# A change to a kernel

A Trainium2 kernel in raw Bass. Each change is traced through the code before it is run; then its result is given, and at the end why.

## The inputs

From the reference program:

~~~python
D_MODEL = 1024
BATCH = 1
SEQ = 256
DEPTH = 2
DEC_BATCH = 8
DEC_SEQ = 8
PAST_LEN = 2048
PAGE_SIZE = 128
N_META = 16
MIX_WIDTH = D_MODEL
POOL_WIDTH = MIX_WIDTH // 2
CONV_WIDTH = MIX_WIDTH - POOL_WIDTH
POOL_WINDOWS = (2, 4, 8, 16)
N_POOL_GROUPS = len(POOL_WINDOWS)
POOL_GROUP = POOL_WIDTH // N_POOL_GROUPS
POOL_BUF = max(POOL_WINDOWS) - 1
CONV_KERNEL = 31
CONV_BUF = CONV_KERNEL - 1
IN_COLS = POOL_WIDTH + 2 * CONV_WIDTH
D_FF = ((8 * D_MODEL // 3 + 255) // 256) * 256
N_EXPERTS = 8
TOP_K = 2
EXPERT_FF = 7 * D_MODEL // 2
N_DENSE = (DEPTH + 1) // 2
N_MOE = DEPTH // 2
RMS_EPS = 1e-6
LN_EPS = 1e-5
kernel_name = 'hybrid_pool_conformer_conv_decoder_step'
_drawn_inputs = setup_inputs
def setup_inputs(seed: int = 0) -> dict:
    key = jax.random.key(seed)
    ks = jax.random.split(key, 24)
    f32 = jnp.float32
    def nrm(k, shape, scale):
        return jax.random.normal(k, shape, f32) * scale
    return {
        'x_prompt': nrm(ks[0], (BATCH, SEQ, D_MODEL), 1.0),
        'x_sample': nrm(ks[1], (DEC_BATCH, DEC_SEQ, D_MODEL), 1.0),
        'state_pool': nrm(ks[2], (DEPTH, DEC_BATCH, POOL_BUF, POOL_WIDTH), 1.0),
        'state_conv': nrm(ks[3], (DEPTH, DEC_BATCH, CONV_BUF, CONV_WIDTH), 0.5),
        'meta_tokens': nrm(ks[4], (N_META, D_MODEL), 1.0),
        'norm1_g': 1.0 + nrm(ks[5], (DEPTH, D_MODEL), 0.02),
        'w_in': nrm(ks[6], (DEPTH, D_MODEL, IN_COLS), D_MODEL ** -0.5),
        'pool_w': nrm(ks[7], (DEPTH, N_POOL_GROUPS, POOL_GROUP, POOL_GROUP), POOL_GROUP ** -0.5),
        'pool_scale': 1.0 + nrm(ks[8], (DEPTH, POOL_WIDTH), 0.02),
        'conv_dw_w': nrm(ks[9], (DEPTH, CONV_KERNEL, CONV_WIDTH), CONV_KERNEL ** -0.5),
        'conv_dw_b': nrm(ks[10], (DEPTH, CONV_WIDTH), 0.02),
        'conv_ln_g': 1.0 + nrm(ks[11], (DEPTH, CONV_WIDTH), 0.02),
        'conv_ln_b': nrm(ks[12], (DEPTH, CONV_WIDTH), 0.02),
        'conv_pw_w': nrm(ks[13], (DEPTH, CONV_WIDTH, CONV_WIDTH), CONV_WIDTH ** -0.5),
        'w_out': nrm(ks[14], (DEPTH, MIX_WIDTH, D_MODEL), MIX_WIDTH ** -0.5),
        'norm2_g': 1.0 + nrm(ks[15], (DEPTH, D_MODEL), 0.02),
        'ffn_w_gate': nrm(ks[16], (N_DENSE, D_MODEL, D_FF), D_MODEL ** -0.5),
        'ffn_w_up': nrm(ks[17], (N_DENSE, D_MODEL, D_FF), D_MODEL ** -0.5),
        'ffn_w_down': nrm(ks[18], (N_DENSE, D_FF, D_MODEL), D_FF ** -0.5),
        'router_w': nrm(ks[19], (N_MOE, D_MODEL, N_EXPERTS), D_MODEL ** -0.5),
        'moe_w_gate': nrm(ks[20], (N_MOE, N_EXPERTS, D_MODEL, EXPERT_FF), D_MODEL ** -0.5),
        'moe_w_up': nrm(ks[21], (N_MOE, N_EXPERTS, D_MODEL, EXPERT_FF), D_MODEL ** -0.5),
        'moe_w_down': nrm(ks[22], (N_MOE, N_EXPERTS, EXPERT_FF, D_MODEL), EXPERT_FF ** -0.5),
        'final_norm_g': 1.0 + nrm(ks[23], (D_MODEL,), 0.02),
    }
def setup_inputs(seed=0):
    import zlib
    import numpy as np
    out = dict(_drawn_inputs(seed))
    spreads = {}
    factors = {}
    for name, (base, spread) in spreads.items():
        noise = np.random.default_rng([zlib.crc32(name.encode()), seed]).standard_normal(out[name].shape)
        drawn = base * np.exp(spread * noise) if base else spread * noise
        out[name] = jnp.asarray(drawn.astype(out[name].dtype))
    for name, factor in factors.items():
        out[name] = (out[name] * factor).astype(out[name].dtype)
    return out
~~~

## The kernel

This version passes the check below. Parts that the changes do not touch are left out, as marked.

~~~python
from contextlib import ExitStack
import concourse.bass as bass
from concourse import mybir
F32 = mybir.dt.float32
F32R = mybir.dt.float32r
I32 = mybir.dt.int32
U32 = mybir.dt.uint32
ALU = mybir.AluOpType
ACT = mybir.ActivationFunctionType
AX_X = mybir.AxisListType.X
ds = bass.ds
P = 128
MM_BANKS = 6
RAW = 6
SPLIT = 3
SLOT = 2048
RSQRT_SEED = float(0x5F3759DF)
def hybrid_trunk(nc, x_prompt, x_sample, state_pool, state_conv, meta_tokens, norm1_g, w_in, pool_w,
                 pool_scale, conv_dw_w, conv_dw_b, conv_ln_g, conv_ln_b, conv_pw_w, w_out, norm2_g,
                 ffn_w_gate, ffn_w_up, ffn_w_down, router_w, moe_w_gate, moe_w_up, moe_w_down,
                 final_norm_g, y_prompt, y_sample, pool_p, conv_p, pool_s, conv_s):
    D = x_prompt.shape[2]
    SEQ, META = x_prompt.shape[1], meta_tokens.shape[0]
    DB, DS = x_sample.shape[0], x_sample.shape[1]
    L = w_in.shape[0]
    PW = state_pool.shape[3]
    CW = state_conv.shape[3]
    PB, CB = state_pool.shape[2], state_conv.shape[2]
    TAPS = conv_dw_w.shape[1]
    FF = ffn_w_gate.shape[2]
    NE = router_w.shape[2]
    EF = moe_w_gate.shape[3]
    KD = D // P
    TP = META + SEQ
    T = TP + DB * DS
    TT = T // 3
    KC = CW // P
    NG = PW // P
    NFT = FF // P
    WINDOWS = [2 << g for g in range(NG)]
    assert (L, KD, KC, NG, T % 3) == (2, 8, 4, 4, 0) and TT <= P
    PSEG, CSEG = PB + TP, CB + TP
    PS1, CS1 = PB + DS, CB + DS
    PEXT, CEXT = PSEG + DB * PS1, CSEG + DB * CS1
    HB = DB // 2
    WIN_ORDER = [2, 4, 3, 5, 0, 1]
    PE_TILES, DVE_TILE = (0, 2, 3), 1
    Y_ORDER = (1, 0, 2, 3)
    DIAG_TAPS = SLOT // P
    PE_TAPS = (TAPS, TAPS, TAPS - 6)
    DIAG_PARTS = [[(0, DIAG_TAPS), (DIAG_TAPS, n)] for n in PE_TAPS]
    N_DIAG = 2 * len(PE_TILES)
    S_DIAG, S_POOL_W, S_PW, S_OUT = 6, 6 + N_DIAG, 8 + N_DIAG, [(9 if i else 7) + N_DIAG + max(i - 1, 0) for i in range(4)]
    MIX_SLOTS = 12 + N_DIAG
    DOWN_PARTS = [[6, 6, 5, 5], [6, 6, 5, 5], [8, 8, 6], [8, 8, 6]]
    FFN_BASE = MIX_SLOTS
    N_GU = 2 * (FF // 256)
    DOWN_BASE = FFN_BASE + N_GU
    MIX_BASE = [0, DOWN_BASE + sum(len(x) for x in DOWN_PARTS)]
    MOE_BASE = MIX_BASE[1] + MIX_SLOTS
    NJ = EF // 512
    ES = 6 * NJ
    assert ES % RAW == 0
    NSEL = NE + 6
    def gate_slot(j):
        return 0 if j == 0 else 6 * j - 2
    def up_slot(j):
        return gate_slot(j) + 2
    def down_slot(j):
        return 6 * j + 8 if j < NJ - 1 else 6 * j + 4
    HALF_DONE = (5, KD - 1)
    GROUP = {}
    def plan(*names):
        for name in names:
            GROUP[name] = len(GROUP)
# ... lines 76 to 90 left out
    N_GROUPS = len(GROUP)
    with ExitStack() as ctx:
        def sem(name):
            return ctx.enter_context(nc.semaphore(name))
        def sb(name, shape, dt=F32, at=ctx):
            return at.enter_context(nc.sbuf_tensor(name, shape, dt))
# ... lines 97 to 102 left out
        before = sb("before", [P, P])
# ... lines 104 to 111 left out
        NG1, NG2, PSC, DWB, LNG, LNB = (0, KD), (16, KD), (32, NG), (40, KC), (48, KC), (56, KC)
        def col(l, which, k):
            c = which[0] + l * which[1] + k
            return params[:, c:c + 1]
        def tap(l, c, j):
            at = 64 + (l * KC + c) * TAPS + j
            return params[:, at:at + 1]
# ... lines 119 to 128 left out
        m_hi = sb("m_hi", [P, KD, T], F32R, mixer)
        m_lo = sb("m_lo", [P, KD, T], F32R, mixer)
# ... lines 131 to 179 left out
        POS = sb("POS", [TT, 3, NSEL], F32, moe)
        GT = sb("GT", [TT, 3, NSEL], F32, moe)
# ... lines 182 to 192 left out
        ps = ctx.enter_context(nc.psum_tensor("ps", [P, 8, 512], F32))
        SUM_BANK, TOKEN_SUMS = ps[:, 6, 0:T], ps[0:TT, 7, 0:3]
        G_, U_, T_, X0, X1, X2 = (ps[:, i, :] for i in (0, 1, 2, 5, 6, 7))
        D_ = ps[:, 3:5, :]
        landed = [sem(f"landed{i}") for i in range(RAW)]
        hi_done, lo_done, w_used = sem("hi_done"), sem("lo_done"), sem("w_used")
        mm_done, evac = sem("mm_done"), sem("evac")
# ... lines 200 to 206 left out
        m_hi_done = sem("m_hi_done")
        e_hi_done, e_lo_done, y_ready = sem("e_hi_done"), sem("e_lo_done"), sem("y_ready")
# ... lines 209 to 214 left out
        rw_landed, conv_step = sem("rw_landed"), sem("conv_step")
# ... lines 216 to 231 left out
        def h_group(i, k):
            return GROUP[[("x", k), ("wout", 0, k), ("down", k)][i]] + 1
        def token_pieces():
            out = []
            for name, start, n in (("meta", 0, META), ("prompt", META, SEQ), ("sample", TP, DB * DS)):
                at = start
                while at < start + n:
                    m = min(start + n, (at // TT + 1) * TT) - at
                    out.append((at // TT, at % TT, m, name, at - start))
                    at += m
            return out
        PIECES = token_pieces()
        SRC = {"meta": meta_tokens, "prompt": x_prompt[0], "sample": x_sample.rearrange("a b d -> (a b) d")}
        DST = {"prompt": y_prompt[0], "sample": y_sample.rearrange("a b d -> (a b) d")}
        def samples(ap):
            return ap.rearrange("p (b t) -> p b t", b=DB)
        def state_dsts(l):
            return [(pool_s[l].rearrange("b r d -> (b r) d"), DB * PB),
                    (conv_s[l, 0:HB].rearrange("b r d -> (b r) d"), DB * PB),
                    (conv_s[l, HB:DB].rearrange("b r d -> (b r) d"), DB * PB),
                    (pool_p[l, 0], PB), (conv_p[l, 0], CB)]
        SUMS = {name: i for i, name in enumerate(
            [("norm", 0), ("spread norm", 0), ("mean", 0), ("var", 0), ("spread var", 0), ("norm", 1),
             ("norm", 2), ("spread norm", 2), ("mean", 1), ("var", 1), ("spread var", 1)])}
        def raw_slot(i):
            return raw[:, i % RAW, :]
        def blk(w, k0, nk, c0, nc_):
            return w[k0 * P:(k0 + nk) * P, c0:c0 + nc_].rearrange("(k p) n -> p k n", p=P), nk, nc_
# ... lines 260 to 278 left out
        SLOTS = dense_slots()
        assert len(SLOTS) == MOE_BASE
        def slot_size(n):
            return SLOTS[n][1] * SLOTS[n][2]
        def is_diag(n):
            return n < MOE_BASE and isinstance(SLOTS[n][0], tuple)
        def loads(n):
            return 16 * sum(not is_diag(m) for m in range(n % RAW, n + 1, RAW))
        DIAG = {MIX_BASE[l] + S_DIAG + k: (l, k) for l in range(L) for k in range(N_DIAG)}
# ... lines 288 to 313 left out
        DENSE_USED, W_BASE = dense_used()
        PASS_USED = [None] * ES
# ... lines 316 to 319 left out
        W_PASS = PASS_USED.count(None)
        N_W = 0
# ... lines 322 to 325 left out
        def wait_used_dense(eng, n):
            s, v = DENSE_USED[n]
            eng.wait_ge(s, v)
        def wait_used_pass(eng, p, i):
            s, per, v = PASS_USED[i % ES]
            if i < 0:
                v -= per
            eng.wait_ge(s, p * per + v)
        def parts(n, size=SLOT):
            return raw[:, n % RAW, 0:size], w_hi[:, n % SPLIT, 0:size], w_lo[:, n % SPLIT, 0:size]
# ... lines 336 to 354 left out
        def split_lo_dense(dve, n):
            r, hi, lo = parts(n, slot_size(n))
            if is_diag(n):
                dve.wait_ge(lo_done, n)
                dve.sem_inc(lo_done, 1)
                return
            dve.wait_ge(hi_done, n + 1)
            nc.vector.tensor_tensor(lo, r, hi.bitcast(F32), ALU.subtract).then_inc(lo_done, 1)
        def split_hi_pass(act, p, i):
            n = MOE_BASE + i
            r, hi, _ = parts(n)
            act.wait_ge(landed[n % RAW], p * (16 * ES // RAW) + loads(n))
            wait_used_pass(act, p, i - SPLIT)
            nc.scalar.activation(hi, r, ACT.Copy).then_inc(hi_done, 1)
        def split_lo_pass(dve, p, i):
            r, hi, lo = parts(MOE_BASE + i)
            dve.wait_ge(hi_done, p * ES + (MOE_BASE + i + 1))
            nc.vector.tensor_tensor(lo, r, hi.bitcast(F32), ALU.subtract).then_inc(lo_done, 1)
        block = ctx.enter_context(nc.Block())
        @block.sync
        def _(sp):
            def reuse(n):
                sp.wait_ge(lo_done, n - RAW + 1)
# ... lines 378 to 425 left out
            def link(ins):
                step[0] += 1
                ins.then_inc(pool_step, 1)
                pool.wait_ge(pool_step, step[0])
# ... lines 430 to 443 left out
            def squares(i):
                if i:
                    pool.wait_ge(sums_done, SUMS[("norm", i - 1)] + 1)
                for k in range(KD):
                    pool.wait_ge(evac, h_group(i, k))
                    if k == 0:
                        link(nc.gpsimd.tensor_tensor(sqs, h[:, 0, :], h[:, 0, :], ALU.mult))
                        continue
                    link(nc.gpsimd.tensor_tensor(sq, h[:, k, :], h[:, k, :], ALU.mult))
                    link(nc.gpsimd.tensor_tensor(sqs, sqs, sq, ALU.add))
                pool.sem_inc(sq_ready, 1)
            def diagonals(l, k):
                n = MIX_BASE[l] + S_DIAG + k
                (_, _, c, a), taps, _ = SLOTS[n]
                if k == 0:
                    pool.wait_ge(tap_hi_done, 1)
                wait_used_dense(pool, n - SPLIT)
                at = (l * KC + c) * TAPS + a
                nc.gpsimd.tensor_tensor(
                    w_hi[:, n % SPLIT, 0:taps * P].rearrange("p (k n) -> p k n", k=taps),
                    ident[:].unsqueeze(1).broadcast_to([P, taps, P]),
                    tap_hi[:, at:at + taps].bitcast(F32).unsqueeze(2).broadcast_to([P, taps, P]), ALU.mult
                ).then_inc(diag_hi_done, 1)
# ... lines 467 to 526 left out
            def fold(x, out):
                n = 2 * NE
                while n > 2:
                    n //= 2
                    link(nc.gpsimd.tensor_tensor(x[:, :, 0:n], x[:, :, 0:n], x[:, :, n:2 * n], ALU.add))
                link(nc.gpsimd.tensor_tensor(out, x[:, :, 0], x[:, :, 1], ALU.add))
# ... lines 533 to 563 left out
        def splitter(eng, split):
            at = [0]
            def to(n):
                while at[0] <= min(n, MOE_BASE - 1):
                    split(eng, at[0])
                    at[0] += 1
            return to, at
        FU = FF // 256
        LOOPS = FU // 3
        GU0 = GROUP[("gu", 0, 0)]
        def gu_bank(uu, x):
            return ps[:, (GU0 + 4 * uu + x) % MM_BANKS, 0:T]
        def split_hi_gu(act, i, s):
            r, hi, _ = parts(FFN_BASE + s)
            act.wait_ge(landed[(FFN_BASE + s) % RAW], i * 16 + loads(FFN_BASE + s))
            act.wait_ge(mm_done, i * 12 + (GU0 + 2 * (s - SPLIT + 1)))
            nc.scalar.activation(hi, r, ACT.Copy).then_inc(hi_done, 1)
        def split_lo_gu(dve, i, s):
            r, hi, lo = parts(FFN_BASE + s)
            dve.wait_ge(hi_done, i * 6 + (FFN_BASE + s + 1))
            nc.vector.tensor_tensor(lo, r, hi.bitcast(F32), ALU.subtract).then_inc(lo_done, 1)
        @block.scalar
        def _(act):
            split_to, split_at = splitter(act, split_hi_dense)
            step = [0]
            for (at, n), w in ((NG1, norm1_g), (NG2, norm2_g), (PSC, pool_scale), (DWB, conv_dw_b),
                               (LNG, conv_ln_g), (LNB, conv_ln_b)):
                act.dma_start(par_rows[at:at + L * n, :], w.rearrange("l (k p) -> (l k) p", p=P)
# ... lines 592 to 594 left out
            def x_hi_parts(i, l, which, ks=range(KD)):
                for k in ks:
                    if k == 0:
                        act.wait_ge(evac, max(h_group(i, 0), GROUP[("params",)] + 1))
                    act.wait_ge(evac, h_group(i, k))
                    nc.scalar.activation(x_hi[:, k, :], h[:, k, :], ACT.Copy, scale=col(l, which, k)
                                         ).then_inc(x_hi_done, 1)
            def mixer_layer(l):
                b = MIX_BASE[l]
                if l == 0:
                    x_hi_parts(0, 0, NG1)
                split_to(b + 2)
                for half in (0, 1):
                    split_to(b + 3 + 2 * half)
                    for i in (0, 1):
                        c = 2 * half + i
# ... lines 611 to 613 left out
                    act.wait_ge(ext_zero, l + 1)
                    for q, c in enumerate(PE_TILES):
                        if c // 2 == half:
                            act.wait_ge(v_done, 8 * l + 2 * c + 1)
# ... lines 618 to 621 left out
                for g in range(NG):
                    split_to(b + S_DIAG + N_DIAG - NG + min(g + 1, NG - 1))
                    if g == 0:
                        act.wait_ge(mm_done, GROUP[("win", l, 2 * WIN_ORDER[-1] + 1)] + 1)
                    if g == NG - 1:
                        split_to(b + S_POOL_W)
                    act.wait_ge(pooled, NG * l + g + 1)
                    nc.scalar.activation(x_hi[:, 4 + g, :], y_pool[:, g, :], ACT.Copy).then_inc(pooled_hi, 1)
                split_to(b + S_OUT[0])
                for c in range(KC):
                    act.wait_ge(ln_centred, KC * l + c + 1)
                    nc.scalar.activation(z[:, c, :], y[:, c, :], ACT.Square).then_inc(ln_sq, 1)
                for g in range(NG):
                    act.wait_ge(mm_done, GROUP[("pool", l, g)] + 1)
                    nc.scalar.activation(m_hi[:, g, :], ps[:, GROUP[("pool", l, g)] % MM_BANKS, 0:T], ACT.Copy,
                                         scale=col(l, PSC, g)).then_inc(m_hi_done, 1)
                split_to(b + S_PW + 1)
                for c in range(KC):
                    act.wait_ge(ln_scaled, KC * l + c + 1)
                    step[0] += 1
                    nc.scalar.activation(z[:, c, :], y[:, c, :], ACT.Silu, scale=col(l, LNG, c), bias=col(l, LNB, c)
                                         ).then_inc(act_step, 1)
                    act.wait_ge(act_step, step[0])
                    nc.scalar.activation(x_hi[:, c, :], z[:, c, :], ACT.Copy).then_inc(ln_act, 1)
                for m in range(KC):
                    act.wait_ge(mm_done, GROUP[("pw", l, m)] + 1)
                    nc.scalar.activation(m_hi[:, NG + m, :], ps[:, GROUP[("pw", l, m)] % MM_BANKS, 0:T], ACT.Copy
                                         ).then_inc(m_hi_done, 1)
                for s in range(4):
                    split_to(b + S_PW + 2 + s)
                    if l == 0:
                        x_hi_parts(1, 0, NG2, (2 * s, 2 * s + 1))
            split_to(0)
            mixer_layer(0)
            def gate_up(i, uu, split):
                u = i * 3 + uu
                split(2 * uu + 2)
                for x in (0, 1):
                    act.wait_ge(gate_scaled, u * 2 + (x + 1))
                    nc.scalar.activation(gs[:, x, :], gs[:, x, :], ACT.Silu).then_inc(silu_done, 1)
                split(2 * uu + 3)
                for x in (0, 1):
                    act.wait_ge(f_ready, u * 2 + (x + 1))
                    nc.scalar.activation(f_hi[:, ds(u * 2 + x, 1), :], us[:, x:x + 1, :], ACT.Copy
                                         ).then_inc(f_hi_done, 1)
# ... lines 667 to 670 left out
            for uu in range(FU - 3 * LOOPS):
                gate_up(LOOPS, uu, lambda s: split_to(FFN_BASE + 6 * LOOPS + s))
            n = DOWN_BASE
            for c, ks in enumerate(DOWN_PARTS):
                for _ in ks:
                    split_to(n + 2)
                    n += 1
                x_hi_parts(2, 1, NG1, (2 * c, 2 * c + 1))
            mixer_layer(1)
            def token_squares(tiles, ready, done):
                for t, i in tiles:
                    ready(t, i)
                    cols = slice(512 * i, 512 * (i + 1))
                    nc.scalar.activation(hn[:, t, cols], yt[:, t, cols], ACT.Square, accum_out=nt[0:TT, t, 2 + i:3 + i]
                                         ).then_inc(done, 1)
# ... lines 686 to 693 left out
            def gathered_hi(p):
                act.wait_ge(gather_done, p * 2 + 2)
                for i, x in enumerate((X0, X1)):
                    nc.scalar.activation(xg_hi[:, 4 * i:4 * i + 4, :], x.rearrange("p (k s) -> p k s", k=4), ACT.Copy
                                         ).then_inc(xg_hi_done, 1)
            def out_hi(p):
                act.wait_ge(d_done, p + 1)
                act.wait_ge(selt_read, p * 2 + 2)
                act.wait_ge(comb_read, p * 6 + 1)
                for i in (0, 1):
                    nc.scalar.activation(o_hi[:, 512 * i:512 * (i + 1)], D_[:, i, :], ACT.Copy, scale=slot_gate[:, 0:1]
                                         ).then_inc(o_hi_done, 1)
# ... lines 706 to 739 left out
        def _(dve):
            split_to, split_at = splitter(dve, split_lo_dense)
            step = [0]
            def link(ins):
                step[0] += 1
                ins.then_inc(dve_step, 1)
                dve.wait_ge(dve_step, step[0])
            def bank(name):
                return ps[:, GROUP[name] % MM_BANKS, :]
            def made(name):
                dve.wait_ge(mm_done, GROUP[name] + 1)
            def rsqrt(a, yy, tt):
                link(nc.vector.tensor_scalar(yy.bitcast(I32), a.bitcast(I32), 1, None, ALU.logical_shift_right))
                link(nc.vector.tensor_scalar(yy.bitcast(I32), yy.bitcast(I32), -1.0, RSQRT_SEED, ALU.mult, ALU.add))
                for _ in range(3):
                    link(nc.vector.tensor_tensor(tt, yy, yy, ALU.mult))
                    link(nc.vector.scalar_tensor_tensor(tt, tt, -0.5, a, ALU.mult, ALU.mult))
                    link(nc.vector.scalar_tensor_tensor(yy, tt, 1.5, yy, ALU.add, ALU.mult))
            def rstd_from_sum(name, n, eps):
                dve.wait_ge(sums_done, SUMS[name] + 1)
                link(nc.vector.tensor_scalar(nrm_a, SUM_BANK, 1.0 / n, eps, ALU.mult, ALU.add))
                dve.sem_inc(sums_read, 1)
                rsqrt(nrm_a, rstd[:], nrm_t)
            def rstd_by_token(name, n, eps):
                dve.wait_ge(sums_done, SUMS[name] + 1)
                link(nc.vector.tensor_scalar(nt[0:TT, :, 0], TOKEN_SUMS, 1.0 / n, eps, ALU.mult, ALU.add))
                dve.sem_inc(sums_read, 1)
                rsqrt(nt[0:TT, :, 0], nt[0:TT, :, 1], nt[0:TT, :, 2])
                nc.vector.tensor_tensor(spread_in.rearrange("p (t n) -> p t n", t=3),
                                        ident[0:TT, 0:TT].unsqueeze(1).broadcast_to([TT, 3, TT]),
                                        nt[0:TT, :, 1:2].broadcast_to([TT, 3, TT]), ALU.mult
                                        ).then_inc(factors_done, 1)
            def x_lo_parts(i, l, which, ks=range(KD)):
                for k in ks:
                    dve.wait_ge(x_hi_done, KD * i + k + 1)
                    nc.vector.scalar_tensor_tensor(x_lo[:, k, :], h[:, k, :], col(l, which, k),
                                                   x_hi[:, k, :].bitcast(F32), ALU.mult, ALU.subtract
                                                   ).then_inc(x_lo_done, 1)
            for k in range(KD):
                made(("x", k))
                nc.vector.tensor_copy(h[:, k, :], bank(("x", k))[:, 0:T]).then_inc(evac, 1)
            split_to(0)
            made(("params",))
            n_par = 64 + L * KC * TAPS
            nc.vector.tensor_copy(params[:], bank(("params",))[:, 0:n_par]).then_inc(evac, 1)
            dve.wait_ge(evac, GROUP[("params",)] + 1)
            def mixer_layer(l):
                b = MIX_BASE[l]
                def conv(chains, taps):
                    for j in taps:
                        for c, pr in chains:
                            if pr:
                                src, dst = conv_ext[:, c, j:j + TP], y[:, c, 0:TP]
                            else:
                                src = samples(conv_ext[:, c, CSEG:CEXT])[:, :, j:j + DS]
                                dst = samples(y[:, c, TP:T])
                            if j == (PE_TAPS[-1] if pr and c == PE_TILES[-1] else 0):
                                ins = nc.vector.tensor_scalar(dst, src, tap(l, c, j), col(l, DWB, c), ALU.mult, ALU.add)
                            else:
                                dve.wait_ge(conv_step, conv_n[0] - len(chains) + 1)
                                ins = nc.vector.scalar_tensor_tensor(dst, src, tap(l, c, j), dst, ALU.mult, ALU.add)
                            ins.then_inc(conv_step, 1)
                            conv_n[0] += 1
                OWN = [(DVE_TILE, True), (DVE_TILE, False), (PE_TILES[0], False)]
                OTHERS = [(PE_TILES[1], False), (PE_TILES[2], False)]
                if l == 0:
                    x_lo_parts(0, 0, NG1)
                split_to(b + 1)
                if l == 0:
                    dve.wait_ge(rw_landed, 16)
                    for k in range(KD):
                        nc.vector.tensor_scalar(rwg[:, k, :], rw[:, k, :], col(1, NG2, k), None, ALU.mult).then_inc(rwg_done, 1)
                split_to(b + 2)
                rstd_by_token(("norm", 2 * l), D, 1e-6)
                split_to(b + 3)
                dve.wait_ge(sums_done, SUMS[("spread norm", 2 * l)] + 1)
                link(nc.vector.tensor_copy(rstd[:], SUM_BANK))
                dve.sem_inc(sums_read, 1)
                for half in (0, 1):
                    s0 = 2 * half
                    split_to(b + s0 + 2)
                    if half:
                        conv(OWN, range(0, 4))
                    for i in (0, 1):
                        g = ("win", l, 2 * WIN_ORDER[s0] + i)
                        made(g)
                        nc.vector.scalar_tensor_tensor(z[:, i, :], bank(g)[:, 0:T], 0.5, rstd[:], ALU.mult, ALU.mult
                                                       ).then_inc(evac, 1)
                    split_to(b + s0 + 3)
                    if half:
                        conv(OWN, range(4, 8))
                    for i in (0, 1):
                        g = ("win", l, 2 * WIN_ORDER[s0 + 1] + i)
                        made(g)
                        link(nc.vector.tensor_tensor(z[:, 2 + i, :], bank(g)[:, 0:T], rstd[:], ALU.mult))
                        dve.sem_inc(z_scaled, 1)
                        dve.sem_inc(evac, 1)
                    if half == 0:
                        made(("past_pool", l))
                        nc.vector.tensor_copy(
                            pool_ext[:, :, PSEG:PEXT].rearrange("p g (b t) -> p g b t", b=DB)[:, :, :, 0:PB],
                            bank(("past_pool", l))[:, 0:NG * DB * PB].rearrange("p (g b t) -> p g b t", g=NG, b=DB)
                        ).then_inc(evac, 1)
                        for i in (0, 1):
                            made(("past_conv", l, i))
                            nc.vector.tensor_copy(
                                conv_ext[:, 2 * i:2 * i + 2, CSEG:CEXT].rearrange("p g (b t) -> p g b t", b=DB)[:, :, :, 0:CB],
                                bank(("past_conv", l, i))[:, 0:2 * DB * CB].rearrange("p (g b t) -> p g b t", g=2, b=DB)
                            ).then_inc(evac, 1)
                        dve.wait_ge(ext_zero, l + 1)
                    for i in (0, 1):
                        c = 2 * half + i
                        dve.wait_ge(tanh_done, KC * l + c + 1)
                        nc.vector.scalar_tensor_tensor(conv_ext[:, c, CB:CSEG], z[:, 2 + i, 0:TP], 1.0, z[:, i, 0:TP],
                                                       ALU.add, ALU.mult).then_inc(v_done, 1)
                        nc.vector.scalar_tensor_tensor(samples(conv_ext[:, c, CSEG:CEXT])[:, :, CB:CS1],
                                                       samples(z[:, 2 + i, TP:T]), 1.0, samples(z[:, i, TP:T]),
                                                       ALU.add, ALU.mult).then_inc(v_done, 1)
                    dve.wait_ge(v_done, 8 * l + 4 * (half + 1))
                    dve.wait_ge(evac, GROUP[("past_conv", l, 1)] + 1)
                    for q, c in enumerate(PE_TILES):
                        if c // 2 == half:
                            dve.wait_ge(e_hi_done, len(PE_TILES) * l + q + 1)
                            nc.vector.tensor_tensor(e_lo[:, q, :], conv_ext[:, c, 0:CSEG], e_hi[:, q, :].bitcast(F32),
                                                    ALU.subtract).then_inc(e_lo_done, 1)
                def pool_in(s):
                    for i in (0, 1):
                        g = 2 * WIN_ORDER[s] + i
                        made(("win", l, g))
                        link(nc.vector.tensor_tensor(pool_ext[:, g, PB:PSEG], bank(("win", l, g))[:, 0:TP],
                                                     rstd[:, 0:TP], ALU.mult))
                        nc.vector.tensor_tensor(samples(pool_ext[:, g, PSEG:PEXT])[:, :, PB:PS1],
                                                samples(bank(("win", l, g))[:, TP:T]), samples(rstd[:, TP:T]),
                                                ALU.mult).then_inc(evac, 1)
                def conv_from_pe(c):
                    made(("conv", l, c))
                    if c == PE_TILES[-1]:
                        link(nc.vector.tensor_tensor(y[:, c, 0:TP], bank(("conv", l, c))[:, 0:TP], y[:, c, 0:TP], ALU.add))
                    else:
                        link(nc.vector.tensor_scalar(y[:, c, 0:TP], bank(("conv", l, c))[:, 0:TP], col(l, DWB, c), None,
                                                     ALU.add))
                    dve.sem_inc(evac, 1)
                    dve.sem_inc(y_ready, 1)
                if l == 0:
                    dve.wait_ge(tap_hi_done, 1)
                    nc.vector.tensor_tensor(tap_lo[:], params[:, 64:], tap_hi[:].bitcast(F32), ALU.subtract
                                            ).then_inc(tap_lo_done, 1)
                for p in (4, 5):
                    split_to(b + p + 2)
                    conv(OWN, range(4 * p - 8, 4 * p - 4))
                    pool_in(p)
                conv(OWN, range(16, TAPS))
                dve.wait_ge(conv_step, conv_n[0])
                dve.sem_inc(y_ready, 1)
                split_to(b + S_POOL_W - 1)
                conv_from_pe(PE_TILES[0])
                conv(OTHERS, range(PE_TAPS[-1]))
                dve.wait_ge(conv_step, conv_n[0])
                conv(OTHERS + [(PE_TILES[-1], True)], range(PE_TAPS[-1], TAPS))
                dve.wait_ge(conv_step, conv_n[0])
                conv_from_pe(PE_TILES[1])
                def pooled_low(g):
                    dve.wait_ge(pooled_hi, NG * l + g + 1)
                    nc.vector.tensor_tensor(x_lo[:, 4 + g, :], y_pool[:, g, :], x_hi[:, 4 + g, :].bitcast(F32),
                                            ALU.subtract).then_inc(pooled_lo, 1)
                for g in range(NG - 1):
                    pooled_low(g)
                conv_from_pe(PE_TILES[2])
                split_to(b + S_POOL_W)
                pooled_low(NG - 1)
                dve.wait_ge(sums_done, SUMS[("mean", l)] + 1)
                for c in range(KC):
                    nc.vector.scalar_tensor_tensor(y[:, c, :], SUM_BANK, -1.0 / CW, y[:, c, :], ALU.mult, ALU.add
                                                   ).then_inc(ln_centred, 1)
                dve.wait_ge(ln_centred, KC * (l + 1))
                dve.sem_inc(sums_read, 1)
                for c in (0, 2):
                    dve.wait_ge(ln_sq, KC * l + c + 2)
                    nc.vector.tensor_tensor(z[:, c, :], z[:, c, :], z[:, c + 1, :], ALU.add).then_inc(sq_pair, 1)
                dve.wait_ge(sq_pair, 2 * l + 2)
                nc.vector.tensor_tensor(z[:, 0, :], z[:, 0, :], z[:, 2, :], ALU.add).then_inc(sq_sum, 1)
                split_to(b + S_PW - 1)
                rstd_by_token(("var", l), CW, 1e-5)
                def pool_out_low(groups):
                    for g in groups:
                        dve.wait_ge(m_hi_done, KD * l + g + 1)
                        nc.vector.scalar_tensor_tensor(m_lo[:, g, :], bank(("pool", l, g))[:, 0:T], col(l, PSC, g),
                                                       m_hi[:, g, :].bitcast(F32), ALU.mult, ALU.subtract).then_inc(evac, 1)
                pool_out_low((0, 1))
                dve.wait_ge(sums_done, SUMS[("spread var", l)] + 1)
                for c in range(KC):
                    nc.vector.tensor_tensor(y[:, c, :], y[:, c, :], SUM_BANK, ALU.mult).then_inc(ln_scaled, 1)
                pool_out_low((2, 3))
                split_to(b + S_PW + 1)
                for c in range(KC):
                    dve.wait_ge(ln_act, KC * l + c + 1)
                    nc.vector.tensor_tensor(x_lo[:, c, :], z[:, c, :], x_hi[:, c, :].bitcast(F32), ALU.subtract
                                            ).then_inc(ln_lo, 1)
                dve.sem_inc(sums_read, 1)
                for m in range(KC):
                    name = ("pw", l, m)
                    dve.wait_ge(m_hi_done, KD * l + NG + m + 1)
                    nc.vector.tensor_tensor(m_lo[:, NG + m, :], bank(name)[:, 0:T], m_hi[:, NG + m, :].bitcast(F32),
                                            ALU.subtract).then_inc(evac, 1)
                for s in range(4):
                    split_to(b + S_PW + 2 + s)
                    if l == 0 and s:
                        x_lo_parts(1, 0, NG2, (2 * s - 2, 2 * s - 1))
                    for i in (0, 1):
                        m = 2 * s + i
                        made(("wout", l, m))
                        nc.vector.tensor_tensor(h[:, m, :], h[:, m, :], bank(("wout", l, m))[:, 0:T], ALU.add
                                                ).then_inc(evac, 1)
                    if l == 1 and m in HALF_DONE:
                        i = HALF_DONE.index(m)
                        for t in range(3):
                            made(("htok", t, i))
                            nc.vector.tensor_copy(yt[:, t, 512 * i:512 * (i + 1)], bank(("htok", t, i))[0:TT, :]
                                                  ).then_inc(evac, 1)
                if l == 0:
                    x_lo_parts(1, 0, NG2, (KD - 2, KD - 1))
                    new_states(0)
            def new_states(l):
                for i, (_, rows) in enumerate(state_dsts(l)):
                    made(("state", l, i))
                    nc.vector.tensor_copy(state_io[0:rows, i, :], bank(("state", l, i))[0:rows, :]).then_inc(evac, 1)
            conv_n = [0]
            mixer_layer(0)
            rstd_from_sum(("norm", 1), D, 1e-6)
            def gate_up(i, uu, split):
                u = i * 3 + uu
                split(2 * uu + 2)
                for x in (0, 1):
                    dve.wait_ge(mm_done, u * 4 + (GU0 + x + 1))
                    nc.vector.tensor_tensor(gs[:, x, :], gu_bank(uu, x), rstd[:], ALU.mult).then_inc(gate_scaled, 1)
                dve.wait_ge(gate_scaled, u * 2 + 2)
                dve.sem_inc(evac, 2)
                split(2 * uu + 3)
                for x in (0, 1):
                    dve.wait_ge(mm_done, u * 4 + (GU0 + x + 3))
                    nc.vector.tensor_tensor(us[:, x, :], gu_bank(uu, 2 + x), rstd[:], ALU.mult).then_inc(evac, 1)
                dve.wait_ge(evac, u * 4 + (GU0 + 4))
                for x in (0, 1):
                    dve.wait_ge(silu_done, u * 2 + (x + 1))
                    nc.vector.tensor_tensor(us[:, x, :], us[:, x, :], gs[:, x, :], ALU.mult).then_inc(f_ready, 1)
                for x in (0, 1):
                    dve.wait_ge(f_hi_done, u * 2 + (x + 1))
                    nc.vector.tensor_tensor(f_lo[:, ds(u * 2 + x, 1), :], us[:, x:x + 1, :],
                                            f_hi[:, ds(u * 2 + x, 1), :].bitcast(F32), ALU.subtract
                                            ).then_inc(f_lo_done, 1)
            with dve.Fori(0, LOOPS) as i:
# ... lines 991 to 993 left out
            for uu in range(FU - 3 * LOOPS):
                gate_up(LOOPS, uu, lambda s: split_to(FFN_BASE + 6 * LOOPS + s))
            n = DOWN_BASE
            for c, ks in enumerate(DOWN_PARTS):
                for part in range(len(ks)):
                    split_to(n + 2)
                    n += 1
                    if part == 1 and c:
                        x_lo_parts(2, 1, NG1, (2 * c - 2, 2 * c - 1))
                for i in (0, 1):
                    name = ("down", 2 * c + i)
                    made(name)
                    hh = h[:, 2 * c + i, :]
                    nc.vector.tensor_tensor(hh, hh, bank(name)[:, 0:T], ALU.add).then_inc(evac, 1)
            x_lo_parts(2, 1, NG1, (KD - 2, KD - 1))
            mixer_layer(1)
            def rstd_tokens():
                link(nc.vector.tensor_tensor(nt[0:TT, :, 3], nt[0:TT, :, 3], nt[0:TT, :, 2], ALU.add))
                link(nc.vector.tensor_scalar(nt[0:TT, :, 0], nt[0:TT, :, 3], 1.0 / D, 1e-6, ALU.mult, ALU.add))
                rsqrt(nt[0:TT, :, 0], nt[0:TT, :, 1], nt[0:TT, :, 2])
            def over_experts(ap):
                return ap.unsqueeze(2).broadcast_to([TT, 3, NE])
# ... lines 1016 to 1027 left out
            dve.wait_ge(top_done, 2)
            nc.vector.tensor_tensor(gt[:, :, 0], top[:, :, 1], top[:, :, 0], ALU.subtract).then_inc(gap_done, 1)
            for t in range(3):
                nc.vector.max_index(out=top_i[:, t, :], in_max=top[:, t, :], in_values=lg[:, t, :]).then_inc(top_done, 1)
# ... lines 1032 to 1048 left out
            def select(p):
                for t in range(3):
                    nc.vector.tensor_scalar(sel[:, t, :], iota_slot[0:TT, :], POS[:, t, ds(p, 1)], None, ALU.is_equal
                                            ).then_inc(sel_ready, 1)
            select(0)
            for t in range(3):
                dve.wait_ge(hn_hi_done, t + 1)
                nc.vector.scalar_tensor_tensor(hn_lo[:, t, :], hn[:, t, :], nt[0:TT, t, 1:2], hn_hi[:, t, :].bitcast(F32),
                                               ALU.mult, ALU.subtract).then_inc(hn_lo_done, 1)
            dve.wait_ge(exp_done, 1)
            link(nc.vector.tensor_scalar(gt[:, :, 2], gt[:, :, 1], 1.0, None, ALU.add))
# ... lines 1060 to 1073 left out
            def gathered_lo(p):
                for i, x in enumerate((X0, X1)):
                    dve.wait_ge(xg_hi_done, p * 2 + (i + 1))
                    nc.vector.tensor_tensor(xg_lo[:, 4 * i:4 * i + 4, :], x.rearrange("p (k s) -> p k s", k=4),
                                            xg_hi[:, 4 * i:4 * i + 4, :].bitcast(F32), ALU.subtract).then_inc(xg_lo_done, 1)
            def out_lo(p):
                for i in (0, 1):
                    dve.wait_ge(o_hi_done, p * 2 + (i + 1))
                    cols = slice(512 * i, 512 * (i + 1))
                    nc.vector.scalar_tensor_tensor(o_lo[:, cols], D_[:, i, :], slot_gate[:, 0:1],
                                                   o_hi[:, cols].bitcast(F32), ALU.mult, ALU.subtract).then_inc(o_lo_done, 1)
            def add_outputs(p, parts_):
                for i in parts_:
                    t, half = divmod(i, 2)
                    dve.wait_ge(comb_done, p * 6 + (i + 1))
                    cols = yt[:, t, 512 * half:512 * (half + 1)]
                    nc.vector.tensor_tensor(cols, cols, (X0, X1, X2)[i % 3][0:TT, :], ALU.add).then_inc(comb_read, 1)
            def hidden(c):
                dve.wait_ge(u_done, c + 1)
                dve.wait_ge(e_silu, c + 2)
                dve.wait_ge(t_done, c + 1)
                nc.vector.tensor_tensor(act_f[:], act_s[:], U_, ALU.mult).then_inc(e_f, 1)
            def expert_pass(p):
                def after(i):
                    for j in range(NJ):
# ... lines 1099 to 1101 left out
                        if i == (up_slot(0) + 1 if j == 0 else down_slot(j - 1) + 1):
                            dve.wait_ge(ft_hi_done, c + 1)
                            nc.vector.tensor_tensor(ft_lo[:], T_.rearrange("p (k s) -> p k s", k=4),
                                                    ft_hi[:].bitcast(F32), ALU.subtract).then_inc(ft_lo_done, 1)
                    if i == 0:
                        out_lo(p)
# ... lines 1108 to 1143 left out
        def _(pe):
            def bank(name):
                return ps[:, GROUP[name] % MM_BANKS, :]
            def group(name):
                q = GROUP[name]
                if q >= MM_BANKS:
                    pe.wait_ge(evac, q - MM_BANKS + 1)
                return ps[:, q % MM_BANKS, :]
            def mm3(out, a_hi, a_lo, b_hi, b_lo, start, stop):
                nc.tensor.matmul(out, a_hi, b_hi, start=start, stop=False)
                nc.tensor.matmul(out, a_hi, b_lo, start=False, stop=False)
                return nc.tensor.matmul(out, a_lo, b_hi, start=False, stop=stop)
            def dense_slot(n, ncol):
                size = slot_size(n)
                _, hi, lo = parts(n, size)
                return (x.rearrange("p (k n) -> p k n", n=ncol) for x in (hi, lo))
            def sums(name, rhs, ready, count):
                i = SUMS[name]
                if i:
                    pe.wait_ge(sums_read, i)
                for c, x in enumerate(rhs):
                    pe.wait_ge(ready, count(c))
                    ins = nc.tensor.matmul(SUM_BANK, ones[:], x, start=(c == 0), stop=(c == len(rhs) - 1))
                ins.then_inc(sums_done, 1)
            def token_sums(name, x, ready, count):
                if SUMS[name]:
                    pe.wait_ge(sums_read, SUMS[name])
                pe.wait_ge(ready, count)
                for t in range(3):
                    ins = nc.tensor.matmul(TOKEN_SUMS[:, t:t + 1], x[:, TT * t:TT * (t + 1)], ones[:, 0:1],
                                           start=True, stop=True)
                ins.then_inc(sums_done, 1)
            def spread(name, n):
                pe.wait_ge(sums_read, SUMS[name])
                pe.wait_ge(factors_done, n)
                nc.tensor.matmul(SUM_BANK, ones[0:TT, :], spread_in, start=True, stop=True).then_inc(sums_done, 1)
            pe.wait_ge(consts, 1)
            pe.wait_ge(x_landed, 16 * len(PIECES))
# ... lines 1182 to 1189 left out
            for l in range(L):
                for c in range(KC):
                    o = 64 + (l * KC + c) * TAPS
                    ins = nc.tensor.transpose(out[:, o:o + TAPS], dw_rows[:, l, P * c:P * (c + 1)], ident[0:TAPS, 0:TAPS])
            ins.then_inc(mm_done, 1)
            def project(name_of, n, i, ncol, k_ready):
                out = group(name_of)
                hi, lo = dense_slot(n, ncol)
                nk = slot_size(n) // ncol
                for k in range(nk):
                    if k_ready:
                        k_ready(k)
                    cols = slice(P * i, P * (i + 1))
                    ins = mm3(out[:, 0:T], hi[:, k, cols], lo[:, k, cols], x_hi[:, k, :], x_lo[:, k, :],
                              k == 0, k == nk - 1)
                ins.then_inc(mm_done, 1)
            def split_ready(n):
                pe.wait_ge(lo_done, n + 1)
            def mixer_layer(l):
                b = MIX_BASE[l]
                def w_in_slot(s):
                    split_ready(b + s)
                    for i in (0, 1):
                        ready = (lambda k: pe.wait_ge(x_lo_done, KD * 2 * l + k + 1)) if s == 0 and i == 0 else None
                        project(("win", l, 2 * WIN_ORDER[s] + i), b + s, i, 256, ready)
# ... lines 1215 to 1236 left out
                def mean_of(c):
                    pe.wait_ge(y_ready, KC * l + Y_ORDER.index(c) + 1)
                    return nc.tensor.matmul(SUM_BANK, ones[:], y[:, c, :], start=(c == Y_ORDER[0]), stop=(c == Y_ORDER[-1]))
                diag_taps = sum(PE_TAPS) * l
                for q, c in enumerate(PE_TILES):
                    out = group(("conv", l, c))
                    pe.wait_ge(e_lo_done, len(PE_TILES) * l + q + 1)
                    for k, (first, end) in enumerate(DIAG_PARTS[q]):
                        n = b + S_DIAG + 2 * q + k
# ... lines 1246 to 1268 left out
                def logits(k):
                    pe.wait_ge(evac, GROUP[("wout", 1, k)] + 1)
                    if k == 0:
                        pe.wait_ge(rwg_done, KD)
                        pe.wait_ge(sums_read, SUMS[("spread var", 1)] + 1)
                    for t in range(3):
                        ins = nc.tensor.matmul(ps[0:TT, 6, NE * t:NE * (t + 1)], h[:, k, TT * t:TT * (t + 1)],
                                               rwg[:, k, :], start=(k == 0 and t == 0), stop=(k == KD - 1 and t == 2))
                    return ins
                def w_out_tile(s, i, ks):
                    out = group(("wout", l, 2 * s + i))
                    hi, lo = dense_slot(b + S_OUT[s], 256)
                    for k in ks:
                        if s == 0:
                            pe.wait_ge(evac, GROUP[("pool", l, k) if k < NG else ("pw", l, k - NG)] + 1)
                        cols = slice(P * i, P * (i + 1))
                        ins = mm3(out[:, 0:T], hi[:, k, cols], lo[:, k, cols], m_hi[:, k, :], m_lo[:, k, :],
                                  k == 0, k == KD - 1)
                    return ins
# ... lines 1288 to 1329 left out
            def gate_up(i, uu):
                u = i * 3 + uu
                for s in (0, 1):
                    pe.wait_ge(lo_done, u * 2 + (FFN_BASE + s + 1))
                    hi, lo = dense_slot(FFN_BASE + 2 * uu + s, 256)
                    for x in (0, 1):
                        pe.wait_ge(evac, u * 4 + (GU0 + 2 * s + x - MM_BANKS + 1))
                        for k in range(KD):
                            cols = slice(P * x, P * (x + 1))
                            ins = mm3(gu_bank(uu, 2 * s + x), hi[:, k, cols], lo[:, k, cols], x_hi[:, k, :], x_lo[:, k, :],
                                      k == 0, k == KD - 1)
                        ins.then_inc(mm_done, 1)
# ... lines 1342 to 1374 left out
            def gather(p, half):
                pe.wait_ge(sel_ready, p * 3 + 3)
                for m in range(4 * half, 4 * half + 4):
                    for t in range(3):
                        for src in (hn_hi, hn_lo):
                            ins = nc.tensor.matmul((X0, X1)[half][:, P * (m % 4):P * (m % 4 + 1)],
                                                   src[:, t, P * m:P * (m + 1)], sel[:, t, :],
                                                   start=(t == 0 and src is hn_hi), stop=(t == 2 and src is hn_lo))
                ins.then_inc(gather_done, 1)
            def combine(p, outputs):
                pe.wait_ge(o_lo_done, p * 2 + 2)
                pe.wait_ge(selt_read, p * 2 + 2)
                for i in outputs:
                    t, half = divmod(i, 2)
                    pe.wait_ge(comb_read, p * 6 + max(i - 1, 1))
                    for o in (o_hi, o_lo):
                        ins = nc.tensor.matmul((X0, X1, X2)[i % 3][0:TT, :], sel_t[:, TT * t:TT * (t + 1)],
                                               o[:, 512 * half:512 * (half + 1)], start=(o is o_hi), stop=(o is o_lo))
                    ins.then_inc(comb_done, 1)
            def expert_pass(p):
                def hidden(j, slot0, out, done):
                    for half in (0, 1):
                        i = slot0 + half
                        pe.wait_ge(lo_done, p * ES + (MOE_BASE + i + 1))
                        _, hi, lo = (x.rearrange("p (k n) -> p k n", k=4) for x in parts(MOE_BASE + i))
                        for k in range(4):
                            kk = 4 * half + k
                            ins = mm3(out, xg_hi[:, kk, :], xg_lo[:, kk, :], hi[:, k, :], lo[:, k, :], kk == 0, kk == 7)
                        ins.then_inc(done if half else w_used, 1)
# ... lines 1404 to 1458 left out
_INS = ['x_prompt', 'x_sample', 'state_pool', 'state_conv', 'meta_tokens', 'norm1_g', 'w_in', 'pool_w', 'pool_scale',
        'conv_dw_w', 'conv_dw_b', 'conv_ln_g', 'conv_ln_b', 'conv_pw_w', 'w_out', 'norm2_g', 'ffn_w_gate', 'ffn_w_up',
        'ffn_w_down', 'router_w', 'moe_w_gate', 'moe_w_up', 'moe_w_down', 'final_norm_g']
def kernel(**inputs):
# ... lines 1463 to 1468 left out
    for name in _INS:
        a = _np.ascontiguousarray(inputs[name])
        arrays[f"in_{name}_dram"] = a
        args.append(nc.dram_tensor(f"in_{name}_dram", a.shape, _mybir.dt.from_np(a.dtype), kind="ExternalInput").ap())
# ... lines 1473 to 1477 left out
    for i, shape in enumerate(outs):
        args.append(nc.dram_tensor(f"out_{i}_dram", tuple(shape), _mybir.dt.float32, kind="ExternalOutput").ap())
# ... lines 1480 to 1483 left out
~~~

## The check

Each version is built for the chip and then run in the instruction-level simulator with its race detector on. The run must end, and the outputs must be finite and agree with the reference within bounds. A version can fail by a data race, a semaphore race, a deadlock, NaN or inf, wrong values, a read of memory that it has not written, or a refusal by the build. The simulator fills memory that was never written with NaN and refuses most reads of bytes that still belong to an earlier tile. The race detector takes semaphore waits and drains, with what follows from them, as order. Queue order serves between TensorE's matmuls and transposes, except in the row-tile case below; on another engine it does not order a compute instruction's write after an earlier compute instruction's read, whatever the distance. It also counts as data races, when nothing orders them, two engines on one PSUM bank and 32-partition quadrant, reads included; two matmuls from different row tiles of one tiling mode into one bank and quadrant; and two Pool instructions in which different Q7 cores both read or both write the same 16 partitions, the cores being counted from each operand's start partition. A wait on an engine's compute instruction covers its earlier compute instructions. Most reads of SBUF or PSUM bytes last written under another tensor's name are refused, padding included.

## Change 1, to the kernel above

~~~diff
--- before.py
+++ after.py
@@ -893,20 +893,21 @@
                 dve.sem_inc(y_ready, 1)
                 split_to(b + S_POOL_W - 1)
                 conv_from_pe(PE_TILES[0])
-                conv(OTHERS, range(PE_TAPS[-1]))
-                dve.wait_ge(conv_step, conv_n[0])
-                conv(OTHERS + [(PE_TILES[-1], True)], range(PE_TAPS[-1], TAPS))
-                dve.wait_ge(conv_step, conv_n[0])
-                conv_from_pe(PE_TILES[1])
                 def pooled_low(g):
                     dve.wait_ge(pooled_hi, NG * l + g + 1)
                     nc.vector.tensor_tensor(x_lo[:, 4 + g, :], y_pool[:, g, :], x_hi[:, 4 + g, :].bitcast(F32),
                                             ALU.subtract).then_inc(pooled_lo, 1)
-                for g in range(NG - 1):
+                conv(OTHERS, range(PE_TAPS[-1]))
+                dve.wait_ge(conv_step, conv_n[0])
+                for g in (0, 1):
                     pooled_low(g)
+                conv(OTHERS + [(PE_TILES[-1], True)], range(PE_TAPS[-1], TAPS))
+                dve.wait_ge(conv_step, conv_n[0])
+                conv_from_pe(PE_TILES[1])
                 conv_from_pe(PE_TILES[2])
+                pooled_low(2)
                 split_to(b + S_POOL_W)
-                pooled_low(NG - 1)
+                pooled_low(3)
                 dve.wait_ge(sums_done, SUMS[("mean", l)] + 1)
                 for c in range(KC):
                     nc.vector.scalar_tensor_tensor(y[:, c, :], SUM_BANK, -1.0 / CW, y[:, c, :], ALU.mult, ALU.add
@@ -918,24 +919,22 @@
                     nc.vector.tensor_tensor(z[:, c, :], z[:, c, :], z[:, c + 1, :], ALU.add).then_inc(sq_pair, 1)
                 dve.wait_ge(sq_pair, 2 * l + 2)
                 nc.vector.tensor_tensor(z[:, 0, :], z[:, 0, :], z[:, 2, :], ALU.add).then_inc(sq_sum, 1)
-                split_to(b + S_PW - 1)
                 rstd_by_token(("var", l), CW, 1e-5)
-                def pool_out_low(groups):
-                    for g in groups:
-                        dve.wait_ge(m_hi_done, KD * l + g + 1)
-                        nc.vector.scalar_tensor_tensor(m_lo[:, g, :], bank(("pool", l, g))[:, 0:T], col(l, PSC, g),
-                                                       m_hi[:, g, :].bitcast(F32), ALU.mult, ALU.subtract).then_inc(evac, 1)
-                pool_out_low((0, 1))
+                split_to(b + S_OUT[0])
                 dve.wait_ge(sums_done, SUMS[("spread var", l)] + 1)
                 for c in range(KC):
                     nc.vector.tensor_tensor(y[:, c, :], y[:, c, :], SUM_BANK, ALU.mult).then_inc(ln_scaled, 1)
-                pool_out_low((2, 3))
-                split_to(b + S_PW + 1)
+                for g in range(NG):
+                    dve.wait_ge(m_hi_done, KD * l + g + 1)
+                    nc.vector.scalar_tensor_tensor(m_lo[:, g, :], bank(("pool", l, g))[:, 0:T], col(l, PSC, g),
+                                                   m_hi[:, g, :].bitcast(F32), ALU.mult, ALU.subtract).then_inc(evac, 1)
+                split_to(b + S_PW)
                 for c in range(KC):
                     dve.wait_ge(ln_act, KC * l + c + 1)
                     nc.vector.tensor_tensor(x_lo[:, c, :], z[:, c, :], x_hi[:, c, :].bitcast(F32), ALU.subtract
                                             ).then_inc(ln_lo, 1)
                 dve.sem_inc(sums_read, 1)
+                split_to(b + S_PW + 1)
                 for m in range(KC):
                     name = ("pw", l, m)
                     dve.wait_ge(m_hi_done, KD * l + NG + m + 1)
~~~

### Trace

1. The diff, in order.
 - Hunk 1a: the `pooled_low` definition moves up. Calls for g = 0, 1 now sit between the two `conv(OTHERS...)` calls, before `conv_from_pe(PE_TILES[1])`. Touches `x_lo[:, 4+g]`, `y_pool`, `x_hi`, `pooled_hi`, `pooled_lo`.
 - Hunk 1b: `pooled_low(2)` moves after `conv_from_pe(PE_TILES[2])`; `pooled_low(3)` stays after slot `S_POOL_W`.
 - Hunk 2a: `split_to(b + S_PW - 1)` before `rstd_by_token` becomes `split_to(b + S_OUT[0])` after it.
 - Hunk 2b: `pool_out_low((0, 1))` and `((2, 3))` become one loop after the four `ln_scaled` multiplies. Touches `m_lo`, pool banks, `evac`.
 - Hunk 2c: `split_to(b + S_PW + 1)` becomes `split_to(b + S_PW)` before `ln_lo`, and `+1` after `sums_read`. Touches `lo_done`, `w_lo`.

2. Slot numbers. `N_DIAG = 2 * 3 = 6`, so S_DIAG = 6 and S_POOL_W = 12. S_PW = 14 and S_OUT = [13, 15, 16, 17], giving 18 mixer slots. Hence S_PW - 1 = 13 = S_OUT[0]: hunk 2a moves the same split. In hunk 2c slots 14 and 15 are split on either side of `ln_lo`. The splitter is monotone, so each slot is still split once, in order.

3. Can `pooled_low(0)` and `(1)` block? They wait for `pooled_hi` 4l+1 and 4l+2. ACT first runs `split_to(b + 8 + min(g+1, 3))`: slot 9 for g=0, slot 10 for g=1. With SPLIT = 3 these need slots 6 and 7 used, both from PE conv tile 0. DVE has already passed `conv_from_pe(PE_TILES[0])`, which waited for that group. ACT also waits for the last win group; DVE met it in `pool_in(5)`. The `pooled` producer on Pool is left out. For k > 0 the printed `diagonals` waits only for slot n-3: k=5 (slot 11) needs slot 8, the first part of conv tile 1 (`PE_TILES[1]`). That PE work needs `e_lo_done`, incremented earlier, and a bank freed by win evacuations. Even if a left-out PE line calls `mean_of` between tiles, tiles 1 and 0 have `y_ready` 1 and 2 already. `mean_of(2)` would need 3, which DVE gives after `pooled_low(1)`; slots 6 to 8 come from PE work before conv tile 1 ends. No printed wait makes a ring.

4. Does the earlier write to `x_lo[:, 4]` overtake a reader? Its previous readers are the win projections. `made(("win", l, 3))` in `pool_in(5)` covers the last one (WIN_ORDER ends in 1, groups 2 and 3), and the Trainium skill's TensorE page says matmuls complete in program order. ACT's wait for the same group also precedes `pooled_hi`. The write is ordered, and `pooled_lo` still rises for g = 0, 1, 2, 3.

5. Is the convolution chain disturbed? `conv` waits for `conv_n - len(chains) + 1`. Before the second call DVE waits for all of `conv_n[0]`, a wait kept above the new loop. Pooled instructions do not increment `conv_step`. The first (tile 3, True) operation is a `tensor_scalar` at j = 25, reading no prior y. After tap 30 the full `conv_step` wait still stands before both `conv_from_pe` calls, so y[:, 3, 0:TP] is complete when it is read and added to.

6. Could `conv_from_pe(PE_TILES[2])` now wait on something `pooled_low(2)` must release? Only PE pool group 2 reads that data. `evac` is a position counter: DVE increments it for conv 0, 1, 2, then pool, then pw, then wout, while waiters use GROUP + 1. Conv 2 therefore precedes pool 0 in GROUP. `mm_done` is likewise positional and incremented by PE in program order, so conv 2 finishes before any pool group. ACT's slot 11 needs slot 8 used and slot 12 needs slot 9 used, both conv tile 1. Nothing requires `pooled_lo` first.

7. Hunk 2a: does anyone need lo 13 before `var` is summed? PE's `token_sums` waits for `sq_sum`, given before. Pool groups use slot 12, split before `pooled_low(3)`. Slot 13 is w_out part 0. The delayed split waits for `hi_done` b+14; ACT does `split_to(b + S_OUT[0])` before its squares, whose `ln_sq` DVE has already consumed. The split passes immediately.

8. The sharper question: `pool_out_low((0, 1))` used to run before the `spread var` wait. Might PE, whose body here is left out, wait for pool evac before issuing that spread? The printed waiters are `w_out_tile` and `group`. `w_out_tile` starts with `group(("wout", l, m))`. With pool p..p+3, pw p+4..p+7 and wout p+8, that group waits for evac of p+2, pool 2. In the old code pool 2 was evacuated after the spread wait, so such a PE order would already have hung. It cannot precede the spread.
 pw 2 and pw 3 reuse the banks of pool 0 and 1. `project` opens one group and then issues its matmuls on `x_lo`, which come from `ln_lo`. pw 0 and pw 1 therefore have to get past `ln_lo`, hence past the spread, before pw 2 opens. pool 0..3 themselves reuse banks of groups before or at conv 0, evacuated earlier.

9. With the new order, are pool evacuations early enough? After `ln_scaled`, DVE waits for `m_hi_done` 8l+1..8l+4. ACT writes those after `mm_done` of pool groups and before `split_to(b + 15)` and Silu, without waiting for `ln_scaled`. DVE then increments `evac` four times, ahead of pw. Positional counts hold: four pool, then four pw.

10. Bank conflicts for the later reads. Pool banks p%6..(p+3)%6 stay held until `evac`; pw 0 and 1 use the other two. ACT's reads of pool g precede `m_hi_done` g+1. While DVE reads one of these banks, ACT is in another pool bank or in SBUF-only Silu work or slot copies. The next user of pool 0's bank is pw 2, of pool 1's pw 3, and of pool 2's and 3's wout 0 and 1, each behind evac. SUM_BANK is bank 6, protected by `sums_read`.

11. `sums_read` after `ln_lo`: a sequencer increment is no completion signal on its own, as the Trainium skill's PSUM page warns. Before it DVE waits for `ln_act` 4(l+1), and ACT gave that only after `ln_scaled` 4(l+1). The multiplies reading SUM_BANK are complete.

12. Hunk 2c deadlock check. pw uses slot 14 (512 × 512 is 2048 per partition, one slot); `lo_done` b+15 arrives before `ln_lo`. ACT's hi 14 needs slot 11 used, hi 15 slot 12 used (pool groups). Neither needs a later DVE step. Raw loading of slot 15 needs `lo_done` b+10 by `reuse`, long met. Slot 15 lo comes before pw evacuations; its `hi_done` b+16 was given before ACT's Silu, so DVE does not stall there. PE first needs slot 15 for wout 2, whose bank waits for pw 0's evac, later than that split.

13. Overwriting `w_lo`: slot 13 takes index 10's place, 14 takes 11's, 15 takes 12's. ACT's hi copy waited for the old slot's use and DVE waits for `hi_done`, so delayed lo writes are ordered. Raw data stays, because slot 19, 20, 21 loads wait for those very `lo_done` counts.

14. `m_lo` at l = 1: the layer 0 readers finished at `made(("wout", 0, 7))`. Operands are unchanged in dtype, engine and shape; no space grows. `x_lo[:, 0:4]` in `ln_lo` is as before.

15. Weighing: no printed line gives a race, wrong count or ring. The riskiest new placement is the pool evacuation behind the `spread var` wait; `group(("wout", ...))` needing pool 2, and `project` needing `ln_lo`, close it. Residual risk lies in the left-out PE and Pool order. The forecast is a pass.

Verdict before the run: it passes the check (chance of passing: 88 in 100).

### Result

The version passed the check.

## Why change 1 passed

A near version failed with a data race:

~~~text
RaceCondition: Single-core race (core 0)
READ(y) without proper synchronization with prior op WRITE(y) which is DVE instruction #233, but this READ is only synchronized with DVE instructions through #221.
[cut]
~~~

From that version to this one:

~~~diff
--- before.py
+++ after.py
@@ -900,9 +900,9 @@
                 conv(OTHERS, range(PE_TAPS[-1]))
                 dve.wait_ge(conv_step, conv_n[0])
-                conv_from_pe(PE_TILES[1])
                 for g in (0, 1):
                     pooled_low(g)
                 conv(OTHERS + [(PE_TILES[-1], True)], range(PE_TAPS[-1], TAPS))
                 dve.wait_ge(conv_step, conv_n[0])
+                conv_from_pe(PE_TILES[1])
                 conv_from_pe(PE_TILES[2])
                 pooled_low(2)
~~~

The easiest break is in `y`. `conv_from_pe(PE_TILES[1])` ends with `dve.sem_inc(y_ready, 1)`, the third of the layer. PE's `mean_of(2)` waits for exactly that count (`Y_ORDER.index(2) + 1` = 3) and reads all of `y[:, 2, :]`. `conv_from_pe` writes only `y[:, c, 0:TP]`. The sample columns of tile 2 come from the chain `(PE_TILES[1], False)` in `OTHERS`, whose taps 25 to 30 run in the second `conv` call. The rule, from the code: `y_ready` may rise only when both parts of the tile are complete. Here the second call, then `dve.wait_ge(conv_step, conv_n[0])`, stand before `conv_from_pe(PE_TILES[1])`, so they are.

The near version placed that call before the second `conv`. Its count of 3 covered only taps 0 to 24 of the samples, and six further writes followed. The message reports a read of `y` ordered only through DVE instruction #221 while #233 had written it. It does not name the reader; it is likely PE's `mean_of(2)`. The moved call is the only difference between the versions.

The moved `pooled_low` calls touch `x_lo`, not `y`. The merged pool evacuations keep their order in `evac`, and slots 13, 14 and 15 are still split once each.

On a chip. No chip run of this version is shown, and a pass in the simulator leaves that open.

The trace in hindsight. The forecast was right. Step 5 decided it: "the full `conv_step` wait still stands before both `conv_from_pe` calls". It drew the conclusion only for `y[:, 3, 0:TP]`; the sample columns of tile 2, which `mean_of(2)` also reads, were not named, so the riskiest place was closed half in words. Step 15 put the main risk at the pool evacuations instead. Steps 3, 6 and 8 rested on left-out lines: the Pool producer, the group plan and the PE order. The pass settles for the checker that none of these makes a ring.

To carry over. When a call that ends in a ready increment by `sem_inc` moves across a split loop of accumulations, list every column range the consumer reads, and check that the last write to each, by whichever chain, is waited for or drained before that increment.
